# A change to a kernel

A Trainium2 kernel in raw Bass. Each change is traced through the code before it is run; then its result is given, and at the end why.

## The inputs

From the reference program:

~~~python
D_MODEL = 1024
BATCH = 1
SEQ = 256
DEPTH = 1
CTX_LEN = 256
GRID_W = 64
POOL_WINDOWS = (2, 4, 8, 16)
POOL_GROUPS = len(POOL_WINDOWS)
POOL_GROUP_DIM = 128
POOL_WIDTH = POOL_GROUPS * POOL_GROUP_DIM
GLA_HEADS = 4
GLA_DK = D_MODEL // 2
GLA_DV = D_MODEL
GLA_HK = GLA_DK // GLA_HEADS
GLA_HV = GLA_DV // GLA_HEADS
GLA_GATE_RANK = 16
GLA_GATE_NORMALIZER = 16.0
GLA_CHUNK = 64
N_BRANCHES = 2
IN_WIDTHS = (POOL_WIDTH, GLA_DK, GLA_DK, GLA_DV, GLA_DV, N_BRANCHES * D_MODEL, 2 * GLA_GATE_RANK)
IN_SPLITS = tuple(int(s) for s in np.cumsum(IN_WIDTHS)[:-1])
D_IN = int(sum(IN_WIDTHS))
N_GROUPS = 4
EXPERTS_PER_GROUP = 8
N_EXPERTS = N_GROUPS * EXPERTS_PER_GROUP
TOP_K_IN_GROUP = 2
D_EXPERT = D_MODEL // 2
MOD_CHUNKS = 6
EPS = 1e-6
DEPTH_2 = 2
HEAD_DIM = 64
N_MIXERS = 2
MOBA_HEADS = 16
MOBA_BLOCK = 256
MOBA_TOPK = 3
MOBA_Q_CHUNK = 32
DIL_GROUPS = ((128, 1), (512, 4), (2048, 16))
DIL_HEADS_PER_GROUP = 4
DIL_HEADS = DIL_HEADS_PER_GROUP * len(DIL_GROUPS)
def setup_inputs(seed=0):
    out = dict(first_inputs(seed))
    for name, value in second_inputs(seed + 1).items():
        if name != "x":
            out[name + "_2"] = value
    return out
def setup_inputs(seed=0):
    import zlib
    import numpy as np
    out = dict(_drawn_inputs(seed))
    spreads = {}
    factors = {'c_ctx': 3.33,
     'norm1_g': 3.456,
     'gla_a2_f': 3.613,
     'gla_a2_b': 3.747,
     'gla_onorm_g': 6.762,
     'pool_scale': 3.187,
     'router_grp_b': 64.0,
     'router_exp_b': 64.0,
     'norm2_g': 8.0}
    for name, (base, spread) in spreads.items():
        noise = np.random.default_rng([zlib.crc32(name.encode()), seed]).standard_normal(out[name].shape)
        drawn = base * np.exp(spread * noise) if base else spread * noise
        out[name] = jnp.asarray(drawn.astype(out[name].dtype))
    for name, factor in factors.items():
        out[name] = (out[name] * factor).astype(out[name].dtype)
    return out
~~~

## The kernel

This version passes the check below. Parts that the changes do not touch are left out, as marked.

~~~python
import numpy as np
import concourse.bass as bass
from concourse import mybir
from contextlib import ExitStack
P = 128
D = 1024
KT = D // P
T = 256
TT = T // P
CH = 64
NCH = T // CH
NH = 4
HV = 256
DK = NH * P
RANK = 16
# ... lines 16 to 19 left out
FF = 4096
# ... lines 21 to 31 left out
def constants():
# ... lines 33 to 43 left out
    for g, w in enumerate(WINDOWS):
        lo = np.clip(t % CH - w // 2, 0, CH)
        hi = np.clip(t % CH + w // 2, 0, CH)
# ... lines 47 to 56 left out
    at, cols, n = {}, [], 0
    for name, a in parts.items():
        a = np.asarray(a, np.float32)
        at[name] = (n, a.shape[1])
# ... lines 61 to 72 left out
CONST_AT, _ = constants()
# ... lines 74 to 88 left out
TURN = [("x", 0, "A"), ("x", 1, "V")]
for _j in range(EXPERTS_PER_TURN):
    TURN += [("up", _j, "V")] + [("w", 0, "A"), ("w", 1, "V")] * (_j == 0) + [("down", _j, "V")]
TURN_AT = {(kind, j): n for n, (kind, j, _) in enumerate(TURN)}
MODS = (0, 2, 1, 3)
# ... lines 94 to 103 stand in the diff
    for l in range(2):
        for i in range(len(PRODUCTS[l])):
            key = product_half(l, i)[:2]
            order += [key] * (key not in order)
        order += [(f"proj{l}", s) for s in range(2)]
        order += [(f"{kind}{l}", s) for s in range(FF // 512) for kind in ("ff_in", "ff_out")]
    return {key: n for n, key in enumerate(order)}
def bank_plan():
    order = [("vectors", 0, "V")]
# ... lines 113 to 136 left out
    for tt in range(TT):
        order += [("hT", 2 * tt, "A"), ("hT", 2 * tt + 1, "A"), ("router", tt, "A")]
    order += [("logits", 0, "V")]
    order += [("rank", 0, "V"), ("count", 0, "V")]
    order += [("moe", (turn, kind, j), o) for turn in range(TURNS) for kind, j, o in TURN]
# ... lines 142 to 148 stand in the diff
SLAB_AT = slab_plan()
_ORDER = bank_plan()
SLABS = list(SLAB_AT)
# ... lines 152 to 170 left out
NFF = FF // 256
PRE = [("w_in", s, u) for s in (2, 3, 1, 4, 0) for u in range(2)]
HALVES = [("w_in", s, u) for s in range(5, 11) for u in range(2)]
# ... lines 174 to 182 left out
HALF_AT = {key: n for n, key in enumerate(HALVES)}
WB, FB = 2, 3
# ... lines 185 to 196 left out
BANK_AT = {(name, i): n for n, (name, i, _) in enumerate(_ORDER)}
OWNER = [o for _, _, o in _ORDER]
def build(nc, a, out):
# ... lines 200 to 206 left out
    with ctx:
# ... lines 208 to 217 left out
        K1 = 1024
# ... lines 219 to 223 left out
        def at(o, *dims):
            n = int(np.prod(dims))
            assert o + n <= ARENA
            names = " ".join(f"x{i}" for i in range(len(dims)))
            v = arena[:, o:o + n] if o + n <= LOW else above[:, o - LOW:o - LOW + n]
            if len(dims) == 1:
                return v
            return v.rearrange(f"p ({names}) -> p {names}", **{f"x{i}": d for i, d in enumerate(dims)})
# ... lines 232 to 238 left out
        x_mod = at(32 * K1, KT, T)
# ... lines 240 to 285 left out
        dcol = at(17 * K1, TT, P)
        dcomb = at(17 * K1 + 256, T)
        def split_at(name, o, *dims):
# ... lines 289 to 296 stand in the diff
        w3lo = split_at("w3lo", 34 * K1, SLAB // 2)
        hres = at(20 * K1, TT, D)
        rsum_ = at(22 * K1, TT, D)
# ... lines 300 to 306 left out
        by_sin = at(35 * K1 + 512, 2, T)
        att = at(34 * K1, 3, TT, GROUP * HD)
        vt = at(36 * K1, 2, TT, GROUP * HD)
# ... lines 310 to 316 stand in the diff
        hidlo = split_at("hidlo", 45 * K1 + 512, HB, 2, T)
        hhi = split_at("hhi", 20 * K1, KT, T)
        hlo = split_at("hlo", 18 * K1, KT, T)
        chi = split_at("chi", 42 * K1, KT, T)
        clo = split_at("clo", 22 * K1, KT, T)
# ... lines 322 to 339 left out
        mod = sb("mod", [P, 2 * KT, 2])
# ... lines 341 to 381 left out
        bank_full = sem("bank_full")
        freed = {"V": sem("bank_freed_by_vector"), "A": sem("bank_freed_by_scalar")}
# ... lines 384 to 394 left out
        d_hT = sem("dense_tokens_ready")
        d_full = sem("dense_bank_full")
        d_act = sem("dense_scalar_done")
# ... lines 398 to 404 stand in the diff
        def freed_by(g):
            return freed[OWNER[g]], sum(o == OWNER[g] for o in OWNER[:g + 1])
        def moved(eng, name, i):
            eng.wait_ge(*freed_by(BANK_AT[name, i]))
        m0 = BANK_AT["moe", (0, "x", 0)]
# ... lines 410 to 415 left out
        def turn_moved(eng, it, kind, j, back=0):
# ... lines 417 to 420 left out
            eng.wait_ge(freed[o], it * per + before)
        def finished(h):
            name, s, u = HALVES[h]
            if h in SUMMED:
                return summed, SUMMED.index(h) + 1
            if h < MIXER_HALVES:
                mixer_use = {"gla_br": ("ygla", 2 * s + u), "w_in": ("g", 2 * (s - 5) + u) if s < 7 else ("gate", 2 * (s - 7) + u)}
                return bank_full, BANK_AT[mixer_use[name]] + 1
# ... lines 429 to 436 stand in the diff
            k, w = src.shape[1], src.shape[2]
            raw = view(SLAB_AT[name, s], k, w)
            if h in SUMMED:
# ... lines 440 to 450 left out
            hi, lo = (t[:, 0:k * w].rearrange("p (k n) -> p k n", k=k) for t in pair)
# ... lines 452 to 489 left out
        def product_bank(i):
            return acc[:, 0, 512 * (i % 2):512 * (i % 2) + 512]
# ... lines 492 to 510 left out
        def w_in(s):
# ... lines 512 to 536 left out
        def _(sp):
# ... lines 538 to 563 left out
            for (name, s), n in SLAB_AT.items():
# ... lines 565 to 619 left out
                elif s == looped:
                    def loads_of_turn(it):
                        for j in range(looped, looped + per):
                            what, before = slab_freed(moe0 + j - ring_)
# ... lines 624 to 647 left out
        def _(act):
# ... lines 649 to 653 left out
            def take(name, i):
                act.wait_ge(bank_full, BANK_AT[name, i] + 1)
                return bank_of(name, i)
# ... lines 657 to 672 left out
            def split_hi(h):
                if h >= len(HALVES):
                    return
                name, s, _ = HALVES[h]
                n = SLAB_AT[name, s]
                act.wait_ge(landed[SLOT_OF[n]], 16 * NTH[n])
                if PRIOR[h] is not None:
                    act.wait_ge(*finished(PRIOR[h]))
                raw, hi, _ = half_of(h)
                if rotates(h):
                    act.activation(in_half(hi, 0), of_half(raw, 0), ACT.Copy)
                    act.activation(in_half(hi, 1), of_half(raw, 1), ACT.Copy).then_inc(G["whi_ready"], 1)
                else:
                    act.activation(hi, raw, ACT.Copy).then_inc(G["whi_ready"], 1)
            def pre_hi(i):
                raw, hi, _ = pre_half(i)
                n = SLAB_AT[PRE[i][:2]]
                act.wait_ge(landed[SLOT_OF[n]], 16 * NTH[n])
                if i >= 2:
                    act.wait_ge(*pre_finished(i - 2))
                act.activation(hi, raw, ACT.Copy).then_inc(G["prehi_ready"], 1)
# ... lines 694 to 697 left out
            for n, (src, name) in enumerate(((ctok, "ctx"), (xtok, "x"))):
# ... lines 699 to 702 left out
                act.wait_ge(G["square_ready"], TT * n + TT)
                pair = slice(TT * n, TT * n + TT)
                act.activation(nstd[:, pair], nss[:, pair], ACT.Sqrt, bias=oeps[:, 0:1], scale=1.0 / D).then_inc(G["nstd_ready"], 1)
            for i in range(4):
                tt, q = divmod(i, 2)
                b = take("c_tiles", i).rearrange("p (k t) -> p k t", k=4)
                act.activation(cT[:, 4 * q:4 * q + 4, tt * P:(tt + 1) * P], b, ACT.Copy).then_inc(freed["A"], 1)
            def c_affine(q):
                act.wait_ge(G["mod_ready"], q + 1)
                for kt in range(4 * q, 4 * q + 4):
                    act.activation(c_mod[:, kt, :], cT[:, kt, :], ACT.Identity, bias=mod[:, kt, 1:2], scale=scale1[:, 1, kt:kt + 1]).then_inc(G["c_ready"], 1)
            def x_hi(q):
                v = slice(4 * q, 4 * q + 4)
                act.wait_ge(G["h_ready"], 4 * q + 4)
                act.activation(hhi[:, v, :], x_mod[:, v, :], ACT.Copy).then_inc(G["hhi_ready"], 1)
            def c_hi(q):
                v = slice(4 * q, 4 * q + 4)
                act.wait_ge(G["c_ready"], 4 * q + 4)
                act.activation(chi[:, v, :], c_mod[:, v, :], ACT.Copy).then_inc(G["chi_ready"], 1)
            moved(act, "c_tiles", 3)
# ... lines 723 to 729 stand in the diff
            mod_rows(1)
            mod_rows(3)
            c_affine(1)
            x_hi(1)
            c_hi(1)
            b = take("lr", 0)
            act.wait_ge(G["lr_ones"], 1)
            for j in (2, 3):
                p_ = slice(32 * j, 32 * j + RANK)
                act.activation(lrT[p_, :], b[p_, 0:T], ACT.Copy).then_inc(G["lr_part"], 1)
            for tt in range(TT):
                for j in range(4):
                    act.activation(ez[j // 2][:, 2 * (j % 2) + tt, :], take("z", (tt, j)), ACT.Abs).then_inc(G["abs_ready"], 1)
                if tt == 0:
                    pre_hi(2)
# ... lines 745 to 750 stand in the diff
            def value_tokens(i):
# ... lines 752 to 758 stand in the diff
            for i in range(4):
                d, hp = divmod(i, 2)
                b = take("cum", i).rearrange("p (h t) -> p h t", h=2)
                act.activation(dec[:, 0, d, 2 * hp:2 * hp + 2, :], b, ACT.Exp)
                ins = act.activation(dec[:, 1, d, 2 * hp:2 * hp + 2, :], b, ACT.Exp, scale=-1.0)
                ins.then_inc(freed["A"], 1)
            for i in range(4):
                d, tt = divmod(i, 2)
                act.activation(remc[:, d, tt, :], take("remc", i), ACT.Exp).then_inc(freed["A"], 1)
            act.wait_ge(G["L_ready"], 4)
# ... lines 769 to 784 left out
            def state(h):
                if h >= 2:
                    act.wait_ge(bank_full, BANK_AT["o", h - 2] + 1)
                act.activation(S0[:, h % 2, :, :], take("s0", h).rearrange("p (d v) -> p d v", d=2), ACT.Copy).then_inc(freed["A"], 1)
            state(0)
            for h in range(NH):
# ... lines 791 to 794 left out
                ins.then_inc(freed["A"], 1)
# ... lines 796 to 800 left out
            act.activation(orstd[:, :, :], oss[:, :, :], ACT.Sqrt, bias=oeps[:, 0:1], scale=1.0 / HV).then_inc(G["ostd_ready"], 1)
            split_hi(0)
            act.activation(utok[:, 0, :], take("u", 0), ACT.Copy).then_inc(freed["A"], 1)
            split_hi(1)
# ... lines 805 to 813 stand in the diff
                ins = act.activation(gates[:, 2 * i:2 * i + 2, :], b.rearrange("p (k t) -> p k t", k=2), ACT.Sigmoid)
                ins.then_inc(freed["A"], 1)
                if i == 1:
                    moved(act, "oT", 3)
                    act.activation(ghi, gT, ACT.Copy).then_inc(G["ghi_ready"], 1)
            for i in range(4):
                split_hi(12 + i + WB)
                act.wait_ge(G["z_ready"], i + 1)
                v = slice(2 * i, 2 * i + 2)
                act.activation(zhi[:, v, :], sq[:, v, :], ACT.Copy).then_inc(G["zhi_ready"], 1)
            for h in range(16 + WB, MIXER_HALVES):
                split_hi(h)
            def token_std(n, tt, src, dst, eps, bias=0.0):
                act.activation(dst, src, ACT.Square, bias=bias, accum_out=lss[:, tt:tt + 1]).then_inc(G["ssq_ready"], 1)
                act.wait_ge(G["ssq_ready"], TT * n + tt + 1)
                act.activation(lstd[:, tt:tt + 1], lss[:, tt:tt + 1], ACT.Sqrt, bias=oeps[:, eps:eps + 1], scale=1.0 / D).then_inc(G["lstd_ready"], 1)
# ... lines 830 to 876 left out
            for g in range(4):
                p_ = slice(32 * g, 32 * g + 32)
# ... lines 879 to 921 left out
            for l in range(2):
                h0 = HALF_AT[f"qkv{l}", 0, 0]
# ... lines 924 to 980 left out
                else:
# ... lines 982 to 998 left out
                    act.wait_ge(G["share_diff"], 1)
                    act.activation(share[:, :, 0:DIL_H], share[:, :, 0:DIL_H], ACT.Exp).then_inc(G["share_exp"], 1)
# ... lines 1001 to 1011 left out
                split_hi(hf)
                for tt in range(TT):
                    layer_std(2 * l + 1, tt)
                    x_high(2 * l + 1, 2 * tt)
                    x_high(2 * l + 1, 2 * tt + 1)
# ... lines 1017 to 1026 stand in the diff
                if l == 0:
                    split_hi(HALF_AT["qkv1", 0, 0])
                for tt in range(TT):
                    layer_std(2 * l + 2, tt)
# ... lines 1031 to 1036 left out
        def _(dve):
# ... lines 1038 to 1042 left out
            def take(name, i):
                dve.wait_ge(bank_full, BANK_AT[name, i] + 1)
                return bank_of(name, i)
# ... lines 1046 to 1048 left out
            def split_lo(h):
                if h >= len(HALVES):
                    return
                raw, hi, lo = half_of(h)
                dve.wait_ge(G["whi_ready"], h + 1)
                if rotates(h):
                    dve.tensor_tensor(in_half(lo, 0), of_half(raw, 0), in_half(hi.bitcast(F32), 0), ALU.subtract)
                    dve.tensor_tensor(in_half(lo, 1), of_half(raw, 1), in_half(hi.bitcast(F32), 1), ALU.subtract).then_inc(G["split_ready"], 1)
                else:
                    dve.tensor_tensor(lo, raw, hi.bitcast(F32), ALU.subtract).then_inc(G["split_ready"], 1)
            def pre_lo(i):
                raw, hi, lo = pre_half(i)
                dve.wait_ge(G["prehi_ready"], i + 1)
                dve.tensor_tensor(lo, raw, hi.bitcast(F32), ALU.subtract).then_inc(G["prelo_ready"], 1)
# ... lines 1063 to 1072 left out
            dve.tensor_copy(cols[:, :], b[:, 0:NVEC]).then_inc(freed["V"], 1)
# ... lines 1074 to 1084 left out
                dve.tensor_tensor(dst, b, dst, ALU.add).then_inc(freed["V"], 1)
# ... lines 1086 to 1090 left out
                    dve.tensor_scalar(src[:, tt, :], src[:, tt, :], nstd[:, TT * n + tt:TT * n + tt + 1], None, ALU.mult).then_inc(G["tn_ready"], 1)
# ... lines 1092 to 1094 left out
                dve.tensor_copy(xT[:, 4 * q:4 * q + 4, tt * P:(tt + 1) * P], b).then_inc(freed["V"], 1)
            def x_lo(q):
                v = slice(4 * q, 4 * q + 4)
                dve.wait_ge(G["hhi_ready"], q + 1)
                dve.tensor_tensor(hlo[:, v, :], x_mod[:, v, :], hhi[:, v, :].bitcast(F32), ALU.subtract).then_inc(G["hlo_ready"], 1)
            def c_lo(q):
                v = slice(4 * q, 4 * q + 4)
                dve.wait_ge(G["chi_ready"], q + 1)
                dve.tensor_tensor(clo[:, v, :], c_mod[:, v, :], chi[:, v, :].bitcast(F32), ALU.subtract).then_inc(G["clo_ready"], 1)
            for q in range(2):
# ... lines 1105 to 1108 left out
                for r in range(2):
                    ins = dve.scalar_tensor_tensor(scale1[:, r, v], mod[:, KT + 4 * q:KT + 4 * q + 4, r], 1.0, col("norm1_g", 4 * q, 4), ALU.add, ALU.mult)
                ins.then_inc(G["mod_ready"], 1)
                moved(dve, "x_tiles", 3)
                dve.wait_ge(G["mod_ready"], q + 1)
                for kt in range(4 * q, 4 * q + 4):
# ... lines 1115 to 1122 stand in the diff
            b = take("lr", 0)
            for j in range(2):
                p_ = slice(32 * j, 32 * j + RANK)
                if j == 1:
                    dve.wait_ge(G["lr_part"], 2)
                ins = dve.tensor_copy(lrT[p_, :], b[p_, 0:T])
            ins.then_inc(freed["V"], 1)
            for tt in range(TT):
                for j in range(4):
                    dve.wait_ge(G["abs_ready"], 4 * tt + j + 1)
                    dve.tensor_scalar(L[:, 2 * j + tt, :], take("z", (tt, j)), 0.0, None, ALU.min).then_inc(freed["V"], 1)
                if tt == 0:
                    pre_lo(2)
# ... lines 1136 to 1148 stand in the diff
            for d in range(2):
                o = CH - 1 if d == 0 else 0
                dve.tensor_copy(decay[:, d, :, :], dec[:, 0, d, :, :].rearrange("p h (n t) -> p h n t", n=NCH)[:, :, :, o])
                link(dve.tensor_tensor(dec[:, 1, d, :, :], dec[:, 1, d, :, :], kT, ALU.mult))
            moved(dve, "remc", 3)
            for i in range(2):
                dve.wait_ge(G["kc_done"], i + 1)
# ... lines 1156 to 1161 left out
            for i in range(2):
# ... lines 1163 to 1166 left out
                ins.then_inc(freed["V"], 1)
# ... lines 1168 to 1186 left out
                dve.tensor_tensor(dst, src, f.unsqueeze(3).to_broadcast([P, NH, f.shape[2], CH]), ALU.mult).then_inc(G["keys_ready"], 1)
# ... lines 1188 to 1194 left out
                dve.tensor_copy(full_[:, :, end, :], queries[:, :, end, :]).then_inc(G["keys_ready"], 1)
# ... lines 1196 to 1203 left out
            for h in range(NH):
                if h >= 2:
                    dve.wait_ge(bank_full, BANK_AT["o", h - 2] + 1)
                for d in range(2):
# ... lines 1208 to 1212 left out
                    dve.tensor_copy(cross[:, h % 2, d, far], b[:, d, far]).then_inc(freed["V"], 1)
                dve.wait_ge(v_step, n_step[0])
                for k in range(2):
                    dve.tensor_tensor(cross[:, h % 2, k, P * k:P * k + P], diagonal[:, 0, k, :], diagonal[:, 1, k, :], ALU.add).then_inc(G["cross_ready"], 1)
                dve.wait_ge(G["cross_ready"], 2 * h + 2)
# ... lines 1218 to 1220 left out
            dve.wait_ge(G["ostd_ready"], 1)
            link(dve.reciprocal(orstd[:, :, :], orstd[:, :, :]))
            for tt in range(TT):
                v = otok[:, tt, :].rearrange("p (h v) -> p h v", h=NH)
                dve.tensor_tensor(v, v, orstd[:, tt, :].unsqueeze(2).to_broadcast([P, NH, HV]), ALU.mult).then_inc(G["on_ready"], 1)
            split_lo(0)
            split_lo(1)
# ... lines 1228 to 1248 stand in the diff
                if s == 7:
                    dve.wait_ge(G["ghi_ready"], 1)
                    dve.tensor_tensor(glo, gT, ghi.bitcast(F32), ALU.subtract).then_inc(G["glo_ready"], 1)
            dve.wait_ge(bc2_in, 16)
            moved(dve, "mod_bc", 9)
            link(dve.scalar_tensor_tensor(bc_gain2, bc_gain2, 1.0, bc_n2, ALU.add, ALU.mult))
            moved(dve, "gate", 7)
            for i in range(4):
                b = take("ypool", i).rearrange("p (k t) -> p k t", k=2)
                ins = dve.tensor_tensor(sq[:, 2 * i:2 * i + 2, :], b, gates[:, 2 * i:2 * i + 2, :], ALU.mult)
                ins.then_inc(freed["V"], 1)
            def z_low(i):
                dve.wait_ge(G["zhi_ready"], i + 1)
                v = slice(2 * i, 2 * i + 2)
# ... lines 1263 to 1278 stand in the diff
                dve.wait_ge(G["lstd_ready"], TT * n + tt + 1)
                link(dve.reciprocal(lrstd[:, tt:tt + 1], lstd[:, tt:tt + 1]))
            def summed_tile(n, tt):
                if tt == 0:
                    dve.wait_ge(acc_full, n + 1)
                else:
                    last = ("w_o", 1, 1) if n == 0 else HALVES[HALF_AT[f"ff_in{n // 2}", 0, 0] - 1] if n % 2 else (f"ff_out{n // 2 - 1}", FF // 512 - 1, 1)
                    dve.wait_ge(*finished(HALF_AT[last]))
# ... lines 1287 to 1289 left out
            def residual_of_mixer(tt, q):
                f = half[q]
                link(dve.tensor_tensor(tmp[:, tt, f], acc[:, tt, f], bc_g1[:, f], ALU.mult))
                dve.tensor_tensor(xres[:, tt, f], tmp[:, tt, f], xres[:, tt, f], ALU.add).then_inc(G["x1_ready"], 1)
            def gained(tt, q, n):
                dve.wait_ge(G["x1_ready"], n)
# ... lines 1296 to 1299 left out
                    dve.scalar_tensor_tensor(h2tok[:, tt, f], tmp[:, tt, f], lrstd[:, tt:tt + 1], bc_sh2[:, f], ALU.mult, ALU.add).then_inc(G["ht_ready"], 1)
# ... lines 1301 to 1325 left out
            dve.tensor_tensor(gdiff, lgg, of_tiles(gm), ALU.subtract).then_inc(G["lg_diff"], 1)
# ... lines 1327 to 1333 left out
            dve.scalar_tensor_tensor(next_, one, -3.0e38, lge, ALU.mult, ALU.add).then_inc(freed["V"], 1)
# ... lines 1335 to 1342 left out
            dve.tensor_tensor(chosen[:, :, :].rearrange(by_group, g=NG), eq, of_groups(grp), ALU.mult).then_inc(G["chosen_ready"], 1)
            dve.tensor_tensor(m2, m2, m1, ALU.subtract).then_inc(G["lg_diff"], 1)
# ... lines 1345 to 1348 left out
                dve.tensor_tensor(pick.rearrange("p a (j s) -> p a j s", s=SLOTS), slots, at_, ALU.is_equal).then_inc(G["pick_ready"], 1)
# ... lines 1350 to 1357 left out
            dve.tensor_tensor(pos[:, :, 0:NE], rank, chosen[:, :, :], ALU.mult).then_inc(freed["V"], 1)
# ... lines 1359 to 1368 left out
            dve.tensor_tensor(comb[:, :, 0:NE].rearrange(by_group, g=NG), one, of_groups(grp), ALU.mult).then_inc(G["comb_ready"], 1)
# ... lines 1370 to 1373 left out
            dve.tensor_scalar(flag[:, :], n_over[:, 0:1], float(CAP), None, ALU.is_gt).then_inc(G["flag_ready"], 1)
# ... lines 1375 to 1380 left out
                    dve.tensor_copy(dst, b).then_inc(freed["V"], 1)
# ... lines 1382 to 1403 left out
                    dve.tensor_copy(dcol, over[:, :, bass.ds(e, 1)].to_broadcast([P, TT, P])).then_inc(G["dcol_ready"], 1)
# ... lines 1405 to 1412 left out
                        dve.tensor_tensor(v, v, dcomb.unsqueeze(1).to_broadcast([P, 2, T]), ALU.mult).then_inc(G["dsilu_scaled"], 1)
# ... lines 1414 to 1425 left out
                dve.tensor_tensor(xlo[:, 4 * q:4 * q + 4, tt * P:(tt + 1) * P], b, v, ALU.subtract).then_inc(freed["V"], 1)
# ... lines 1427 to 1430 left out
                    dve.scalar_tensor_tensor(hres[:, tt, f], acc[:, tt, f], lrstd[:, tt:tt + 1], fin_g[:, f], ALU.mult, ALU.mult).then_inc(G["ht_ready"], 1)
# ... lines 1432 to 1468 left out
            for l in range(2):
                h0 = HALF_AT[f"qkv{l}", 0, 0]
# ... lines 1471 to 1482 left out
                    dve.scalar_tensor_tensor(by_sin, b, scale, st, ALU.mult, ALU.mult).then_inc(G["rope_read"], 1)
                    dve.wait_ge(*rotated_by(l, i))
                    dve.tensor_tensor(dst[:, 0, :], by_cos[:, 0, :], by_sin[:, 1, :], ALU.subtract)
                    dve.tensor_tensor(dst[:, 1, :], by_cos[:, 1, :], by_sin[:, 0, :], ALU.add).then_inc(G["rot_ready"], 1)
                def masked(g, j):
# ... lines 1488 to 1491 left out
                    dve.tensor_tensor(sc[:, j, :], ring[:, j, 0:SC_W], masks[:, g if l else 0, :], ALU.add).then_inc(G["masked"], 1)
# ... lines 1493 to 1496 left out
                    dve.tensor_reduce(nmax[:, 1, h:h + 1], sc[:, j, P:SC_W], AX.X, ALU.max, negate=True).then_inc(G["max_ready"], 1)
# ... lines 1498 to 1507 left out
                    dve.tensor_tensor(by_head(att[:, g % 3, :, :]), src, f, ALU.mult).then_inc(G["scaled_ready"], 1)
# ... lines 1509 to 1516 left out
                def low(g):
# ... lines 1518 to 1520 left out
                    dve.tensor_tensor(attlo[:, v, :], b, atthi[:, v, :].bitcast(F32), ALU.subtract).then_inc(G["attlo_ready"], 1)
# ... lines 1522 to 1541 left out
                else:
# ... lines 1543 to 1568 left out
                    dve.tensor_tensor(grouped(f12), over_groups(least[:, :, :]), grouped(n12), ALU.subtract).then_inc(G["share_diff"], 1)
                    dve.wait_ge(G["exp_ready"], heads_before(1, 3))
                    dve.wait_ge(G["share_exp"], 1)
# ... lines 1572 to 1575 left out
                    for g in range(2):
                        dve.wait_ge(G["att_ready"], g + 1)
# ... lines 1578 to 1580 left out
                    dve.wait_ge(G["weighted_done"], groups_before(1, 2) + 1)
# ... lines 1582 to 1584 left out
                    split_lo(h1_ + 2)
                hf = HALF_AT[f"ff_in{l}", 0, 0]
                split_lo(hf)
                layer_norm(2 * l + 1, ln_mix, (ln_in[0], 32 * (l + 1)))
                for i in range(1, FB):
# ... lines 1590 to 1606 stand in the diff
                if l == 0:
                    split_lo(HALF_AT["qkv1", 0, 0])
                layer_norm(2 * l + 2, ln_mlp, (ln_in[1], 32 * (l + 1)))
                if l == 0:
                    split_lo(HALF_AT["qkv1", 0, 0] + 1)
        @block.tensor
        def _(pe):
            def bank(name, i):
                g = BANK_AT[name, i]
                if g >= RB:
                    pe.wait_ge(*freed_by(g - RB))
                return bank_of(name, i)
# ... lines 1619 to 1622 left out
            def full(ins):
                ins.then_inc(bank_full, 1)
            def done(ins):
                ins.then_inc(used, 1)
# ... lines 1627 to 1649 left out
            def weights(h):
                pe.wait_ge(G["split_ready"], h + 1)
                return half_of(h)[1:]
            def f_half(b, h, hi, lo, ks=KT):
                wh, wl = weights(h)
                for kt in range(ks):
                    for j in range(2):
                        m = slice(j * P, (j + 1) * P)
# ... lines 1658 to 1664 stand in the diff
                    if w is wl:
                        pe.wait_ge(G["split_ready"], h + 1)
                    for kt in range(KT):
                        if kt % 4 == 0 and x is xlo:
                            moved(pe, "xT", (n, 2 + kt // 4))
# ... lines 1670 to 1679 stand in the diff
            full(pe.transpose(b[:, 0:NVEC], rows[0:NVEC, :], ident[0:NVEC, 0:NVEC]))
            for n, (name, src) in enumerate((("c_tiles", ctok), ("x_tiles", xtok))):
                for i in range(4):
                    pe.wait_ge(G["tn_ready"], TT * n + i // 2 + 1)
                    turn(name, i, src, *divmod(i, 2))
            def mod_rows(s):
                if s == 0:
                    pe.wait_ge(G["scol_ready"], 1)
# ... lines 1688 to 1710 left out
            def t_columns(h, hi, lo, tt):
                wh, wl = weights(h)
# ... lines 1713 to 1723 left out
            def t_half(h, hi, lo, k0, first, last, f0, tiles=(0, 1), ready=None):
                wh, wl = weights(h)
# ... lines 1726 to 1754 left out
            def keys_x(u, passes, i):
                _, wh, wl = pre_half(u)
# ... lines 1757 to 1765 left out
            def t_pre(o, i, hi, lo, tt):
                u = PRE[i][2]
                _, wh, wl = pre_half(i)
                t_ = slice(tt * P, (tt + 1) * P)
                for k in range(KT // 2):
# ... lines 1771 to 1773 left out
                    ins = pe.matmul(o, lo[:, kt, t_], wh[:, k, :], start=False, stop=(kt == KT - 1), skip_group_check=True)
                return ins
            for s in MODS[:2]:
                mod_rows(s)
            for s in MODS[:2]:
# ... lines 1779 to 1786 stand in the diff
                mod_rows(s)
            for s in MODS[2:]:
                mod_cols(s)
            pe.wait_ge(G["clo_ready"], 1)
# ... lines 1791 to 1793 left out
            for kt in range(KT):
                pe.wait_ge(G["h_ready"], kt + 1)
                pe.wait_ge(G["c_ready"], kt + 1)
# ... lines 1797 to 1801 left out
            def gates_of(tt):
                moved(pe, "lr", 0)
                for j in range(4):
                    p_ = slice(32 * j, 32 * j + RANK + 1)
# ... lines 1806 to 1851 left out
            banks = [bank("qT", i) for i in range(2)]
            for u in range(2):
                pe.wait_ge(G["prelo_ready"], 4 + u + 1)
                _, wh, wl = pre_half(4 + u)
# ... lines 1856 to 1954 left out
            def z_ready(kt):
# ... lines 1956 to 2007 left out
            def experts(it, first, last=False):
# ... lines 2009 to 2039 left out
                for j in range(EXPERTS_PER_TURN):
# ... lines 2041 to 2070 left out
                    for i in range(2):
                        if not first or j or i:
                            pe.wait_ge(G["put_done"], it * 8 * EXPERTS_PER_TURN + (8 * j + 4 * i))
                        for g in range(4):
                            tt, p_ = (g + i) % 2, slice(32 * g, 32 * g + 32)
# ... lines 2076 to 2113 left out
            turned_tokens(1, hres)
            for l in range(2):
                h0 = HALF_AT[f"qkv{l}", 0, 0]
                def project(i, kt):
# ... lines 2118 to 2124 stand in the diff
                    wh, wl = weights(h0 + i) if kt == 0 else half_of(h0 + i)[1:]
                    b = product_bank(i)
                    for j in range(2):
                        o, first, last = b[:, j * T:(j + 1) * T], kt == 0 and j == 0, kt == KT - 1
# ... lines 2129 to 2136 left out
                    if kt == KT - 1:
                        ins.then_inc(G["projected"], 1)
                def scores(g):
                    pe.wait_ge(G["rot_ready"], 2 * groups_before(l, g) + 2)
                    if g:
                        pe.wait_ge(G["pT_ready"], heads_before(l, g))
# ... lines 2143 to 2145 left out
                    for tt, keys in ((0, P), (1, T)):
                        o = slice(P * tt, P * tt + keys)
                        for half in range(2):
                            for j in range(GROUP):
                                p_ = slice(32 * j, 32 * j + 32)
# ... lines 2151 to 2159 left out
                def weighted(g, j):
# ... lines 2161 to 2165 left out
                    b, p_ = output_bank(l), pT[g % 2 if l else 0][:, j, :]
# ... lines 2167 to 2181 left out
                def proj_step(g, tt, k):
                    if tt == 0 and k == 0:
                        pe.wait_ge(G["attlo_ready"], groups_before(l, g) + 1)
                    wh, wl = weights(h1_ + g) if tt == 0 and k == 0 else half_of(h1_ + g)[1:]
                    t_ = slice(tt * P, (tt + 1) * P)
                    hi, lo = atthi[:, 2 * g + k, t_], attlo[:, 2 * g + k, t_]
# ... lines 2188 to 2228 left out
                else:
# ... lines 2230 to 2248 left out
                    for g in range(2):
                        pe.wait_ge(G["pT_ready"], heads_before(1, 2) + 2 + g)
# ... lines 2251 to 2259 left out
                        for k in range(2):
                            proj_step(g, tt, k)
                    proj_last(2)
# ... lines 2263 to 2274 stand in the diff
                    hidden_in(i)
                    if i < NFF - 1:
                        hidden_out(i - 1).then_inc(summed, 1)
                hidden_out(NFF - 2, (0,))
                hidden_out(NFF - 1, (0,))
                hidden_out(NFF - 2, (1,)).then_inc(summed, 1)
                i = NFF - 1
                t_columns(HALF_AT[f"ff_out{l}", i // 2, i % 2], hidhi[:, i % HB], hidlo[:, i % HB], 1).then_inc(summed, 1)
# ... lines 2283 to 2301 left out
~~~

## The check

Each version is built for the chip and then run in the instruction-level simulator with its race detector on. The run must end, and the outputs must be finite and agree with the reference within bounds. A version can fail by a data race, a semaphore race, a deadlock, NaN or inf, wrong values, a read of memory that it has not written, or a refusal by the build. The simulator fills memory that was never written with NaN and refuses most reads of bytes that still belong to an earlier tile. The race detector takes semaphore waits and drains, with what follows from them, as order. Queue order serves between TensorE's matmuls and transposes, except in the row-tile case below; on another engine it does not order a compute instruction's write after an earlier compute instruction's read, whatever the distance. It also counts as data races, when nothing orders them, two engines on one PSUM bank and 32-partition quadrant, reads included; two matmuls from different row tiles of one tiling mode into one bank and quadrant; and two Pool instructions in which different Q7 cores both read or both write the same 16 partitions, the cores being counted from each operand's start partition. A wait on an engine's compute instruction covers its earlier compute instructions. Most reads of SBUF or PSUM bytes last written under another tensor's name are refused, padding included.

## Change 1, to the kernel above

~~~diff
--- before.py
+++ after.py
@@ -94,10 +94,10 @@
 MIXER_SLOT = {("mod", 0): 2, ("mod", 2): 1, ("mod", 1): 6, ("mod", 3): 2, ("w_in", 2): 0, ("w_in", 3): 1, ("w_in", 1): 0,
               ("w_in", 4): 1, ("w_in", 0): 0, ("w_in", 5): 1, ("w_in", 6): 2, ("w_in", 7): 3, ("w_in", 8): 0, ("w_in", 9): 1,
               ("w_in", 10): 2, ("pool_br", 0): 3, ("gla_br", 0): 0, ("gla_br", 1): 1, ("w_o", 0): 2, ("w_o", 1): 3}
-MIXER_SLOT.update({("mod", s): 2 for s in range(4, 12)})
+MIXER_SLOT.update({("mod", s): 1 if s == 9 else 2 for s in range(4, 12)})
 def slab_plan():
     order = [("mod", 0), ("mod", 2), ("w_in", 2), ("mod", 1), ("mod", 3), ("w_in", 3), ("mod", 4), ("mod", 5), ("w_in", 1), ("mod", 6), ("w_in", 4), ("mod", 7), ("w_in", 0)]
-    order += [("mod", 8), ("w_in", 5), ("mod", 9), ("mod", 10), ("mod", 11)]
+    order += [("mod", 8), ("mod", 9), ("mod", 10), ("w_in", 5), ("mod", 11)]
     order += [("w_in", s) for s in range(6, 11)]
     order += [("pool_br", 0), ("gla_br", 0), ("gla_br", 1), ("w_o", 0), ("w_o", 1)]
     order += [("moe", s) for s in range(3 * NE)]
@@ -142,7 +142,7 @@
     order += [("xT", (0, i), "V") for i in range(4)]
     for l in range(2):
         order += [("xT", (2 * l + 1, i), "V") for i in range(4)]
-        order += [(f"ff{l}", i, "A") for i in range(FF // 256)]
+        order += [(f"ff{l}", (i, j), "V") for i in range(FF // 256) for j in range(2)]
         if l == 0:
             order += [("xT", (2, i), "V") for i in range(4)]
     return order
@@ -289,8 +289,8 @@
             t = nc.alloc_sbuf_tensor_at(name, [P, int(np.prod(dims))], F32R, offset=arena_at + 4 * o)
             names = " ".join(f"x{i}" for i in range(len(dims)))
             return t[:, :].rearrange(f"p ({names}) -> p {names}", **{f"x{i}": d for i, d in enumerate(dims)})
-        xhi = split_at("xhi", 18 * K1, KT, T)
-        xlo = split_at("xlo", 16 * K1, KT, T)
+        xboth = split_at("xboth", 16 * K1, 2, KT, T)
+        xlo, xhi = xboth[:, 0, :, :], xboth[:, 1, :, :]
         whi = split_at("whi", 24 * K1, WB, SLAB // 2)
         wlo = split_at("wlo", 28 * K1, WB, SLAB // 2)
         w3hi = split_at("w3hi", 36 * K1, SLAB // 2)
@@ -310,7 +310,8 @@
         rot = at(37 * K1, 2, 2, T)
         sc = at(44 * K1, GROUP, SC_W)
         masks = at(44 * K1 + 6 * SC_W, 3, SC_W)
-        hsq = at(32 * K1, 2, 512)
+        hsq = at(32 * K1, 2, 2, T)
+        hsum = at(33 * K1, 2, 2, T)
         squared = [at(45 * K1 + 512, D), at(42 * K1, D)]
         HB = 3
         hidhi = split_at("hidhi", 44 * K1, HB, 2, T)
@@ -398,7 +399,7 @@
         d_vec = sem("dense_hidden_ready")
         v_step = sem("vector_step")
         a_step = sem("scalar_step")
-        names = "x1_ready ssq_ready lstd_ready centred_sum ht_ready hid_ready hhi_ready hlo_ready chi_ready clo_ready prehi_ready prelo_ready pre_used kT_done kc_done kT_ready ghi_ready glo_ready zhi_ready zlo_ready abs_ready L_ready lr_ones whi_ready split_ready xhi_ready xlo_ready atthi_ready chosen_ready flag_ready pick_ready put_ready dcol_ready dsilu_scaled scol_zero scol_ready square_ready nstd_ready tn_ready mod_ready c_ready exp1_ready lr_part keys_ready cross_ready h_ready ez_ready ostd_ready on_ready z_ready lg_diff rexp_ready comb_ready ssq_half out_stored eps_ready ttok_ready gain_ready s1_ready hidT_ready put_done projected rope_read rot_ready value_ready scored masked max_ready exp_ready turned_done pT_ready weighted_done att_ready share_diff share_exp scaled_ready crossed_done attlo_ready".split()
+        names = "x1_ready ssq_ready lstd_ready centred_sum ht_ready hid_ready hlow_ready hsq_ready hhi_ready hlo_ready chi_ready clo_ready prehi_ready prelo_ready pre_used kT_done kc_done kT_ready ghi_ready glo_ready zhi_ready zlo_ready abs_ready L_ready lr_ones whi_ready split_ready xhi_ready xlo_ready atthi_ready chosen_ready flag_ready pick_ready put_ready dcol_ready dsilu_scaled scol_zero scol_ready square_ready nstd_ready tn_ready mod_ready c_ready exp1_ready lr_part keys_ready cross_ready h_ready ez_ready ostd_ready on_ready z_ready lg_diff rexp_ready comb_ready ssq_half out_stored eps_ready ttok_ready gain_ready s1_ready hidT_ready put_done projected rope_read rot_ready value_ready scored masked max_ready exp_ready turned_done pT_ready weighted_done att_ready share_diff share_exp scaled_ready crossed_done attlo_ready".split()
         G = {n: sem(n) for n in names}
         def bank_of(name, i):
             return ring[:, BANK_AT[name, i] % RB, :]
@@ -429,8 +430,7 @@
             l, i = int(name[-1]), 2 * s + u
             if name[:-1] == "qkv":
                 return G["projected"], l * len(PRODUCTS[0]) + h - HALF_AT[name, 0, 0] + 1
-            name = f"ff{l}"
-            return bank_full, BANK_AT[name, i] + 1
+            return bank_full, BANK_AT[f"ff{l}", (i, 1)] + 1
         def half_of(h):
             name, s, u = HALVES[h]
             src = slab_source(name, s)
@@ -723,7 +723,6 @@
             mod_rows(0)
             mod_rows(2)
             pre_hi(0)
-            x_hi(0)
             c_affine(0)
             c_hi(0)
             pre_hi(1)
@@ -745,6 +744,7 @@
             act.wait_ge(G["abs_ready"], 8)
             for half in range(2):
                 act.activation(ez[half], ez[half], ACT.Exp, scale=-1.0).then_inc(G["exp1_ready"], 1)
+            pre_hi(3)
             for half in range(2):
                 act.wait_ge(G["exp1_ready"], half + 1)
                 act.activation(ez[half], ez[half], ACT.Ln, bias=1.0).then_inc(G["ez_ready"], 1)
@@ -752,7 +752,6 @@
                 s, j = divmod(i, 4)
                 dst = (vx, vc)[j // 2]
                 act.activation(dst[:, j % 2, 512 * s:512 * s + 512], take("v", i), ACT.Copy).then_inc(freed["A"], 1)
-            pre_hi(3)
             mod_rows(4)
             value_tokens(0)
             value_tokens(1)
@@ -805,9 +804,11 @@
             act.activation(utok[:, 1, :], take("u", 1), ACT.Copy).then_inc(freed["A"], 1)
             for i in range(4):
                 b = take("g", i)
-                split_hi(i + WB)
+                if i < 3:
+                    split_hi(i + WB)
                 ins = act.activation(gT[:, 2 * i:2 * i + 2, :], b.rearrange("p (k t) -> p k t", k=2), ACT.Silu)
                 ins.then_inc(freed["A"], 1)
+            split_hi(3 + WB)
             for i in range(8):
                 b = take("gate", i)
                 split_hi(4 + i + WB)
@@ -1017,10 +1018,16 @@
                 for i in range(1, FB):
                     split_hi(hf + i)
                 for i in range(NFF):
-                    b = take(f"ff{l}", i)
-                    if NFF * l + i >= 2:
-                        act.wait_ge(G["hid_ready"], 3 * (NFF * l + i - 2) + 3)
-                    act.activation(hsq[:, i % 2, :], b, ACT.Relu).then_inc(freed["A"], 1)
+                    c = NFF * l + i
+                    for j in range(2):
+                        b = take(f"ff{l}", (i, j))
+                        if c >= 2 and j == 0:
+                            act.wait_ge(G["hsq_ready"], c - 1)
+                        act.activation(hsum[:, i % 2, j, :], b[:, 0:T], ACT.Copy).then_inc(G["hlow_ready"], 1)
+                    act.wait_ge(G["hsq_ready"], c + 1)
+                    if i >= HB:
+                        act.wait_ge(*finished(HALF_AT[f"ff_out{l}", (i - HB) // 2, (i - HB) % 2]))
+                    act.activation(hidhi[:, i % HB, :, :], hsq[:, i % 2, :, :], ACT.Copy).then_inc(G["hid_ready"], 1)
                     for j in (2 * i + 2, 2 * i + 3):
                         if FB <= j < 2 * NFF:
                             split_hi(hf + j)
@@ -1115,8 +1122,10 @@
                     dve.tensor_scalar(x_mod[:, kt, :], xT[:, kt, :], scale1[:, 0, kt:kt + 1], mod[:, kt, 0:1], ALU.mult, ALU.add).then_inc(G["h_ready"], 1)
                 dve.wait_ge(G["h_ready"], 4 * q + 4)
                 if q == 0:
+                    dve.tensor_copy(hhi[:, v, :], x_mod[:, v, :]).then_inc(G["hhi_ready"], 1)
+                x_lo(q)
+                if q == 0:
                     pre_lo(0)
-                x_lo(q)
                 c_lo(q)
                 if q == 0:
                     pre_lo(1)
@@ -1136,13 +1145,13 @@
             for i in range(2):
                 dve.wait_ge(G["kT_done"], i + 1)
                 dve.tensor_copy(kT[:, 2 * i:2 * i + 2, :], kT_bank(i).rearrange("p (h t) -> p h t", h=2)).then_inc(G["kT_ready"], 1)
+            pre_lo(3)
             moved(dve, "z", (1, 3))
             for half in range(2):
                 dve.wait_ge(G["ez_ready"], half + 1)
                 for st in (2 * half, 2 * half + 1):
                     v = L[:, 2 * st:2 * st + 2, :]
                     dve.tensor_tensor(v, v, ez[half][:, 2 * (st % 2):2 * (st % 2) + 2, :], ALU.subtract).then_inc(G["L_ready"], 1)
-            pre_lo(3)
             mod_bc(4)
             dve.wait_ge(G["kT_ready"], 2)
             moved(dve, "cum", 3)
@@ -1228,21 +1237,23 @@
             for i in range(2):
                 ins = dve.tensor_copy(pooled[:, 2 * i:2 * i + 2, :], take("pool", i).rearrange("p (g t) -> p g t", g=2))
                 ins.then_inc(freed["V"], 1)
+            split_lo(WB)
             for i in range(2):
                 b = take("y1", i).rearrange("p (g t) -> p g t", g=2)
                 dve.tensor_scalar(y1[:, 2 * i, :], b[:, 0, :], col("pool_scale", 2 * i), None, ALU.mult)
                 ins = dve.tensor_scalar(y1[:, 2 * i + 1, :], b[:, 1, :], col("pool_scale", 2 * i + 1), None, ALU.mult)
                 ins.then_inc(freed["V"], 1)
-            for i in range(4):
-                split_lo(i + WB)
+            split_lo(1 + WB)
+            split_lo(2 + WB)
             for i in range(4):
                 tt, q = divmod(i, 2)
                 b = take("oT", i).rearrange("p (k r t) -> p k r t", k=2, r=2)
-                moved(dve, "g", 3)
+                moved(dve, "g", (1, 3)[q])
                 for r in range(2):
                     v = gT[:, 4 * q:4 * q + 4, tt * P:(tt + 1) * P].rearrange("p (k r) t -> p k r t", r=2)[:, :, r, :]
                     ins = dve.scalar_tensor_tensor(v, b[:, :, r, :], col("gla_onorm_g", r), v, ALU.mult, ALU.mult)
                 ins.then_inc(freed["V"], 1)
+            split_lo(3 + WB)
             for s in range(7, 11):
                 split_lo(4 + 2 * (s - 7) + WB)
                 split_lo(4 + 2 * (s - 7) + 1 + WB)
@@ -1263,16 +1274,14 @@
                 dve.tensor_tensor(zlo[:, v, :], sq[:, v, :], zhi[:, v, :].bitcast(F32), ALU.subtract).then_inc(G["zlo_ready"], 1)
             for i in range(4):
                 b = take("ygla", i).rearrange("p (k t) -> p k t", k=2)
-                split_lo(12 + i + WB)
                 v = gates[:, KT + 2 * i:KT + 2 * i + 2, :]
                 ins = dve.tensor_tensor(v, b, v, ALU.mult)
                 ins.then_inc(freed["V"], 1)
                 moved(dve, "ygla", i)
                 z = sq[:, 2 * i:2 * i + 2, :]
                 dve.tensor_tensor(z, z, v, ALU.add).then_inc(G["z_ready"], 1)
-                if i:
-                    z_low(i - 1)
-            z_low(3)
+                split_lo(12 + i + WB)
+                z_low(i)
             split_lo(16 + WB)
             split_lo(16 + 1 + WB)
             def rstd(n, tt):
@@ -1590,17 +1599,17 @@
                     split_lo(hf + i)
                 for i in range(NFF):
                     c = NFF * l + i
-                    moved(dve, f"ff{l}", i)
-                    v = hsq[:, i % 2, :]
-                    dve.tensor_tensor(v, v, v, ALU.mult).then_inc(G["hid_ready"], 1)
-                    if i >= HB:
-                        dve.wait_ge(*finished(HALF_AT[f"ff_out{l}", (i - HB) // 2, (i - HB) % 2]))
-                    dve.wait_ge(G["hid_ready"], 3 * c + 1)
-                    v3 = v.rearrange("p (k t) -> p k t", k=2)
-                    hi = hidhi[:, i % HB, :, :]
-                    dve.tensor_copy(hi, v3).then_inc(G["hid_ready"], 1)
-                    dve.wait_ge(G["hid_ready"], 3 * c + 2)
-                    dve.tensor_tensor(hidlo[:, i % HB, :, :], v3, hi.bitcast(F32), ALU.subtract).then_inc(G["hid_ready"], 1)
+                    s, v = hsum[:, i % 2, :, :], hsq[:, i % 2, :, :]
+                    for j in range(2):
+                        b = take(f"ff{l}", (i, j))
+                        dve.wait_ge(G["hlow_ready"], 2 * c + j + 1)
+                        dve.tensor_tensor(s[:, j, :], b[:, T:2 * T], s[:, j, :], ALU.add).then_inc(freed["V"], 1)
+                    moved(dve, f"ff{l}", (i, 1))
+                    if c >= 2:
+                        dve.wait_ge(G["hid_ready"], 2 * c - 2)
+                    dve.scalar_tensor_tensor(v, s, 0.0, s, ALU.max, ALU.mult).then_inc(G["hsq_ready"], 1)
+                    dve.wait_ge(G["hid_ready"], 2 * c + 1)
+                    dve.tensor_tensor(hidlo[:, i % HB, :, :], v, hidhi[:, i % HB, :, :].bitcast(F32), ALU.subtract).then_inc(G["hid_ready"], 1)
                     for j in (2 * i + 2, 2 * i + 3):
                         if FB <= j < 2 * NFF:
                             split_lo(hf + j)
@@ -1658,7 +1667,16 @@
                         ins = three(b[:, j * T:(j + 1) * T], wh[:, kt, m], wl[:, kt, m], hi[:, kt, :], lo[:, kt, :],
                                     kt == 0 and j == 0, kt == ks - 1)
                 full(ins)
-            def first_half(b, h, n):
+            def pair_half(banks, h):
+                wh, wl = weights(h)
+                for j, b in enumerate(banks):
+                    m = slice(j * P, (j + 1) * P)
+                    for kt in range(KT):
+                        pe.matmul(b.rearrange("p (s t) -> p s t", s=2), wh[:, kt, m], xboth[:, :, kt, :], start=(kt == 0), stop=False,
+                                  skip_group_check=True)
+                        ins = pe.matmul(b[:, T:2 * T], wl[:, kt, m], xhi[:, kt, :], start=False, stop=(kt == KT - 1), skip_group_check=True)
+                    full(ins)
+            def first_half(bank_part, h, n, done):
                 _, wh, wl = half_of(h)
                 pe.wait_ge(G["whi_ready"], h + 1)
                 for w, x in ((wh, xhi), (wh, xlo), (wl, xhi)):
@@ -1670,10 +1688,11 @@
                         elif kt % 4 == 0 and w is wh:
                             pe.wait_ge(G["xhi_ready"], 4 * n + 2 + kt // 4 + 1)
                         for j in range(2):
-                            ins = pe.matmul(b[:, j * T:(j + 1) * T], w[:, kt, j * P:(j + 1) * P], x[:, kt, :],
-                                            start=(w is wh and x is xhi and kt == 0 and j == 0), stop=(w is wl and kt == KT - 1),
-                                            skip_group_check=True)
-                return ins
+                            o, opens = bank_part(j, x is xlo)
+                            ins = pe.matmul(o, w[:, kt, j * P:(j + 1) * P], x[:, kt, :], start=(w is wh and x is xhi and kt == 0 and opens),
+                                            stop=(w is wl and kt == KT - 1), skip_group_check=True)
+                            if w is wl and kt == KT - 1:
+                                done(j, ins)
             pe.wait_ge(ident_in, 16)
             pe.wait_ge(rows_in, 16 * len(VEC_ROWS))
             b = bank("vectors", 0)
@@ -1779,8 +1798,8 @@
                 mod_cols(s)
             kept_busy(acc[:, 1, 512:], 8, P)
             pe.wait_ge(G["prehi_ready"], 1)
-            for p_, (what, n) in enumerate(((G["hhi_ready"], 1), (G["prelo_ready"], 1), (G["hlo_ready"], 1))):
-                pe.wait_ge(what, n)
+            for p_, what in ((0, G["hhi_ready"]), (2, G["hlo_ready"]), (1, G["prelo_ready"])):
+                pe.wait_ge(what, 1)
                 for i in range(2):
                     keys_x(0, (p_,), i)
             for s in MODS[2:]:
@@ -2118,7 +2137,12 @@
                     kind, g = PRODUCTS[l][i]
                     if i == 0:
                         if kt == 0:
-                            first_half(product_bank(0), h0, 2 * l).then_inc(G["projected"], 1)
+                            def half_bank(j, low):
+                                return product_bank(0)[:, j * T:(j + 1) * T], j == 0
+                            def half_done(j, ins):
+                                if j:
+                                    ins.then_inc(G["projected"], 1)
+                            first_half(half_bank, h0, 2 * l, half_done)
                         return
                     if kt == 0 and i >= 2:
                         product_read(pe, l, i - 2)
@@ -2263,12 +2287,15 @@
                 turned_tokens(2 * l + 2, hres)
                 def hidden_in(i):
                     h = HALF_AT[f"ff_in{l}", i // 2, i % 2]
+                    banks = [bank(f"ff{l}", (i, j)) for j in range(2)]
                     if i == 0:
-                        full(first_half(bank(f"ff{l}", 0), h, 2 * l + 1))
+                        def bank_part(j, low):
+                            return banks[j][:, 0:T] if low else banks[j][:, T:2 * T], True
+                        first_half(bank_part, h, 2 * l + 1, lambda j, ins: full(ins))
                     else:
-                        f_half(bank(f"ff{l}", i), h, xhi, xlo)
+                        pair_half(banks, h)
                 def hidden_out(i, tiles=(0, 1)):
-                    pe.wait_ge(G["hid_ready"], 3 * (NFF * l + i) + 3)
+                    pe.wait_ge(G["hid_ready"], 2 * (NFF * l + i) + 2)
                     return t_half(HALF_AT[f"ff_out{l}", i // 2, i % 2], hidhi[:, i % HB], hidlo[:, i % HB], 0, i == 0, i == NFF - 1, 0, tiles)
                 hidden_in(0)
                 for i in range(1, NFF):
~~~

### Trace

1. Hunks in order.
   - `MIXER_SLOT`/`slab_plan`: mod 9 goes to slab slot 1; the load order becomes mod 8, mod 9, mod 10, w_in 5, mod 11.
   - `bank_plan`: two V-owned ring banks per ff chunk.
   - `xboth` at 16K1 replaces `xhi`/`xlo`.
   - `hsq` is reshaped at 32K1; `hsum` is new at 33K1.
   - Two new semaphores: `hlow_ready`, `hsq_ready`.
   - `finished` uses the `(i, 1)` bank.
   - ACT: `x_hi(0)` removed, `pre_hi(3)` earlier, `split_hi(3 + WB)` later, ff loop rewritten.
   - DVE: hhi copy for q 0, `x_lo` earlier, `pre_lo(3)` earlier, `split_lo` spread out, oT wait by q, `z_low(i)` unshifted, ff loop rewritten.
   - PE: `pair_half`, new `first_half`, pass order of `keys_x`, `hid_ready` target.

2. Slab order. Slot 1 now holds w_in 4, mod 9, w_in 5; slot 2 holds mod 7, mod 8, mod 10, mod 11. Could w_in 5 wait for a mod 9 that is consumed only after w_in 5 is needed? ACT first needs w_in 5 at `split_hi(0)`. From there through the gate and z loops the printed ACT code has no `mod_rows` call, and DVE has no `mod_bc` call from `split_lo(0)` to `moved(dve, "mod_bc", 9)`. So the rows of mods 5 to 11 are taken earlier on both engines. PE's place for them and the `slab_freed` body are left out. Mod 9's load waits for w_in 4, as w_in 5's load did one place ahead of it before. No cycle shows.

3. `xboth`: 2·8·256 = 4096 words, 16K1 to 20K1. Index 0 is 16K1 (xlo), index 1 is 18K1 (xhi): the old addresses. Every writer and reader now goes through one tensor name. Closed.

4. `pair_half`, j = 0: `wh[:, kt, m]` against `xboth[:, :, kt, :]`, 2·256 = 512 moving columns, into a bank of 512 fp32. At kt 0 start covers the whole bank. Columns 0:T hold wh·xlo, columns T:2T hold wh·xhi plus the wl·xhi matmul. Their sum is the three-term product. One `full` per bank, two per chunk, matching `BANK_AT`.

5. `first_half` for ff. Start is set on wh, xhi, kt 0, for both j, since `bank_part` returns True and the banks differ. That writes T:2T and clears the bank's bits. xlo then writes 0:T without start. The Trainium skill's PSUM page says that a matmul without the flag overwrites where the bit is clear and sets it, so kt 0 overwrites and kt 1 to 7 add. `done` fires at wl, kt 7, once for j 0 and once for j 1, in order. For `project`, `opens` is `j == 0` and only j 1 increments `projected`: one increment, as before.

6. Ring counts. ff takes 32 banks per layer and was 16. All are V-owned, and DVE increments `freed["V"]` per bank in plan order. `freed["A"]` no longer counts ff, and ACT no longer increments it there. `hidden_in` asks for both banks before either is filled, which needs only banks released by earlier chunks if RB is at least 4. RB is left out; the attention code reads `ring[:, j, ...]` for j up to GROUP − 1.

7. The ff loop, c = 0. ACT waits bank_full, copies b[0:T] to hsum[0, 0], `hlow_ready` 1; then j 1, 2. DVE waits bank_full and `hlow_ready` 1 before it reads T:2T, so the two engines never read one bank together. The add has one PSUM input. Its completion frees the bank, after ACT's read. `moved(dve, f"ff{l}", (i, 1))` waits both adds before the `scalar_tensor_tensor`, which gives max(s, 0)·s, the squared relu. `hsq_ready` 1. ACT writes hidhi, `hid_ready` 1. DVE waits 1, writes hidlo, `hid_ready` 2. PE waits 2·0 + 2.

8. Can `hid_ready` be met by the wrong increments, since two engines raise it? ACT's high copy of c = 5 waits `hsq_ready` 6; DVE raises that after the hidlo of c = 4, and a wait covers DVE's earlier instructions. So values go 10 (low 4), 11 (high 5), 12 (low 5): strictly serial. Layer 1, c = 16: DVE waits 33, PE 34. No ambiguity.

9. Reuse.
   - hsum, c = 2: ACT waits `hsq_ready` ≥ 1, so chunk 0's stt has read both halves.
   - hsq, c = 2: DVE waits `hid_ready` ≥ 2, after ACT's and DVE's reads of chunk 0. c = 31 waits 60 = 2·29 + 2. Right.
   - hidhi, i = 3: ACT waits `finished` of ff_out 0 for PE's read, and `hsq_ready` 4 covers DVE's hidlo read of chunk 0.
   - hidlo, i = 3: DVE has no `finished` wait now. Its `hid_ready` wait of 7 is met by ACT's copy, which came after `finished`, so the order follows transitively.
   - Layer 1, i < 3: hidhi overlies `sc`, 44K1 to 45.5K1. DVE's writes of `sc` precede `hsq_ready`, and PE's work precedes bank_full.

10. `hsum` at 33K1 to 34K1. Printed neighbours are x_mod (32K1 to 34K1, early), wlo ending at 32K1 if SLAB // 2 is 2048, and `w3lo` and `att` from 34K1. Other views are left out, so a live buffer there cannot be excluded by the printed lines. ACT's first write waits the ff bank, hence all attention before it.

11. Does PE run dry? in(2) needs chunk 0's two banks, freed by DVE without any later PE result. Chunk 3 waits ff_out 0, issued after in(1). `PRIOR` for an ff_in half waits its `(i, 1)` bank, after both banks used the weights. Progress holds.

12. hhi. DVE has waited `h_ready` 4 before the copy; `x_lo(0)` waits `hhi_ready` 1. ACT's `x_hi(1)` waits `h_ready` 8, raised by DVE after the copy, so increments keep their order. `v` is the slice already used in `scale1[:, r, v]`. PE's loop now waits hhi, hlo, prelo, with pass numbers 0, 2, 1 tied to the same events as before; pass 0 is still first. The body of `keys_x` is partly left out. Earlier owners of 20K1 are also left out; DVE has waited all token tiles.

13. `pre_hi(3)` before Ln. It waits `pre_finished(1)`, PE's use of w_in 2. Would PE need Ln's result first? L feeds cum, while DVE waits `kT_done` for both key banks ahead of `pre_lo(3)`. No printed line makes the keys depend on L, though the PE lines are left out.

14. g and split order. `split_hi(2)` waits g 0 full, 3 waits g 1, 4 waits g 2, 5 waits g 3. ACT raises `whi_ready` in order 2, 3, 4, 5, and DVE takes them in that order. `split_lo(2)` precedes y1 now: it needs g 0, whose half 0 is already split. `split_lo(4)` needs g 2, which needs `split_lo(2)`. The old code ran `split_lo(5)`, hence g 3 full, before oT, so PE issues every g without oT being freed. For oT, q = 0 touches gT tiles 0 to 3, written by g 0 and g 1; the wait on g 1 covers them, and q = 1 waits g 3.

15. z loop. z_ready 1, then `split_lo(14)` waits `split_hi(14)`, which waits ygla 0; `z_low(0)` waits zhi 1. ACT's order is split 14, zhi 0, split 15. PE gets half 14 before ygla 2. No cycle.

16. Weighing. No certain fault was found. The remaining doubts are left-out lines, among them a buffer at 33K1 and PE's place for mods 9 to 11. The riskiest new access is DVE's hidlo write without its own `finished` wait; `dve.wait_ge(G["hid_ready"], 2 * c + 1)` closes it. The forecast is a pass.

Verdict before the run: it passes the check (chance of passing: 82 in 100).

### Result

The version passed the check. It also gave the right result on a Trainium2 chip.

## Why change 1 passed

A near version deadlocked:

~~~text
DeadlockException: Deadlock detected!
simulate(): machine quiescent with 7 timeline(s) still parked — deadlock:
  Core 0: ACT waits for PE, PE waits for ACT.
  The program has branches, so an instruction said to be still to come may never run.
  Core 0: ACT is stuck at I-1220 (Activation, kernel.py:686): accumulated_half_done (Sem130) is 10 and must be >= 11. PE I-8400 (Matmult, kernel.py:1755) would add 1, but comes 24 instructions after I-8376, where PE is stuck; 32 more instructions would add to it.
[cut]
~~~

From that version to this one:

~~~diff
--- before.py
+++ after.py
@@ -2296,5 +2296,5 @@
                         pair_half(banks, h)
                 def hidden_out(i, tiles=(0, 1)):
-                    pe.wait_ge(G["hid_ready"], 3 * (NFF * l + i) + 3)
+                    pe.wait_ge(G["hid_ready"], 2 * (NFF * l + i) + 2)
                     return t_half(HALF_AT[f"ff_out{l}", i // 2, i % 2], hidhi[:, i % HB], hidlo[:, i % HB], 0, i == 0, i == NFF - 1, 0, tiles)
                 hidden_in(0)
~~~

The easiest place to break is the PE's count on `hid_ready`. The old DVE loop raised it three times per chunk; now ACT raises it once (`hidhi`) and DVE once (`hidlo`). The passing line waits `2 * (NFF * l + i) + 2`, exactly the value after chunk i's low part: 2 for chunk 0, 34 for chunk 16.

The near version kept `3 * (NFF * l + i) + 3`. In layer 0, `hidden_out(0)` wants 3 and `hidden_out(1)` wants 6. Chunks 1 and 2, already issued by PE, still supply those, late. `hidden_out(2)` wants 9, but it stands right after `hidden_in(3)`, and four chunks give at most 8. The ninth increment belongs to chunk 4, whose `hidden_in(4)` comes later on PE.

The message fits: ACT waits for `accumulated_half_done` 11 at 10, which a PE matmul 24 instructions past the stuck I-8376 would raise. Likely I-8376 opens `hidden_out(2)`, and ACT is in `split_hi`, waiting for that product to release a weight buffer; the PE semaphore and `PRIOR` are not printed.

The rule comes from the code: a wait must not ask for more increments than can come without the work behind it. No chip run of the near version is shown; by the code, the same wait could not be met there.

The trace in hindsight. Steps 7 and 8 decided it: two increments per chunk, serial, with PE waiting 2·0 + 2 and then 34. Step 9's reuse waits recount correctly (c = 31 waits 60 = 2·29 + 2), and step 11 gave part of the PE order in which the near version's wait cannot be met. Steps 2, 6, 10, 12 and 13 rested partly on left-out lines: PE's place for mods 9 to 11, RB, owners of 33K1 and 20K1, `keys_x`, `pre_finished`. The pass settles these doubts for the simulator, and the separate chip run gave the right result.

To carry over. When a change alters how many increments a loop trip makes on a semaphore, recompute every wait on it and compare each target with what can come without the work behind the wait, past the first trips, since early over-large waits can still be met by later chunks.
